# A change to a kernel

A Trainium2 kernel in raw Bass. Each change is traced through the code before it is run; then its result is given, and at the end why.

## The inputs

From the reference program:

~~~python
D_MODEL = 2048
BATCH = 1
SEQ = 256
DEPTH = 1
HEAD_DIM = 64
A_Q_HEADS = 12
A_KV_HEADS = 4
A_GROUP = A_Q_HEADS // A_KV_HEADS
WINDOW = 128
BLOCK = 128
B_HEADS = 12
C_HEADS = 4
C_HEAD_DIM = 128
MEM_TOKENS = 256
N_BRANCHES = 3
A_WIDTH = A_Q_HEADS * HEAD_DIM
A_KV_WIDTH = A_KV_HEADS * HEAD_DIM
B_WIDTH = B_HEADS * HEAD_DIM
C_WIDTH = C_HEADS * C_HEAD_DIM
EPS = 1e-6
NEG = -1e30
IN_SIZES = (A_WIDTH, A_KV_WIDTH, A_KV_WIDTH, A_WIDTH,
            B_WIDTH, B_WIDTH, B_WIDTH, B_WIDTH, B_HEADS,
            C_WIDTH, C_WIDTH,
            N_BRANCHES * D_MODEL)
IN_WIDTH = sum(IN_SIZES)
IN_OFFSETS = tuple(int(o) for o in np.cumsum(IN_SIZES)[:-1])
N_MEM = 256
CONV_WIDTH = D_MODEL // 2
CONV_K = 3
HG_HEADS = 8
HG_KEY_DIM = 128
HG_VAL_DIM = D_MODEL // 2 // HG_HEADS
HG_FWIDTH = HG_HEADS * HG_KEY_DIM
HG_VWIDTH = HG_HEADS * HG_VAL_DIM
HG_CHUNK = 64
LOG_TINY = 1e-30
MEM_HEADS = 4
MEM_HEAD_DIM = D_MODEL // 2 // MEM_HEADS
BRANCH_WIDTH = D_MODEL // 2
def setup_inputs(seed=0):
    out = dict(first_inputs(seed))
    for name, value in second_inputs(seed + 1).items():
        if name != "x":
            out[name + "_2"] = value
    return out
def setup_inputs(seed=0):
    import zlib
    import numpy as np
    out = dict(_drawn_inputs(seed))
    spreads = {}
    factors = {'norm_gain': 6.48,
     'mem_norm_gain': 8.0,
     'q_gain_a': 8.0,
     'k_gain_a': 8.0,
     'sinks_a': 54.904,
     'q_gain_b': 8.0,
     'k_gain_b': 8.0,
     'q_gain_c': 8.0,
     'k_gain_c': 8.0,
     'hg_norm_w_2': 200.0,
     'norm_mix_post_2': 104.276,
     'norm_mem_2': 200.0,
     'norm_ffn_pre_2': 77.742,
     'norm_ffn_post_2': 165.503,
     'conv_ffn_b_2': 200.0,
     'conv_mix_w_2': 4.508,
     'norm_mix_pre_2': 8.0,
     'mem_2': 2.878,
     'w_mem_kv_2': 2.872}
    for name, (base, spread) in spreads.items():
        noise = np.random.default_rng([zlib.crc32(name.encode()), seed]).standard_normal(out[name].shape)
        drawn = base * np.exp(spread * noise) if base else spread * noise
        out[name] = __import__('jax').numpy.asarray(drawn.astype(out[name].dtype))
    for name, factor in factors.items():
        out[name] = (out[name] * factor).astype(out[name].dtype)
    return out
~~~

## The kernel

This version passes the check below. Parts that the changes do not touch are left out, as marked.

~~~python
from contextlib import ExitStack
import numpy as np
import concourse.bass as bass
from concourse import mybir
F32 = mybir.dt.float32
F32R = mybir.dt.float32r
U8 = mybir.dt.uint8
ALU = mybir.AluOpType
ACT = mybir.ActivationFunctionType
AX = mybir.AxisListType.X
P = 128
D = 2048
S = 256
T = S // P
KT = D // P
NB = 512
EPS = 1e-6
# ... lines 18 to 20 left out
HD = 64
AH, AKV, AG = 12, 4, 3
BH = 12
CH, CD = 4, 128
AW, AKW, BW, CW = AH * HD, AKV * HD, BH * HD, CH * CD
# ... lines 26 to 30 left out
BR = D // 2
HH, HK = 8, 128
MH, MD = 4, 256
FF = 5632
FT = FF // P
HQ_AT, MQ_AT, G2_AT = 3 * BR, 7 * BR, 8 * BR
LOG_TINY = float(np.log(np.float32(1e-30)))
LEVELS = [1, 2, 4, 8, 16, 32, 64]
V_NORM, V_MEM, V_MIX, V_MEM2, V_FFN = (0, 0), (0, 16), (0, 32), (0, 48), (0, 64)
V_CONV, V_HG = (0, 80), (0, 104)
# ... lines 41 to 46 left out
def shape_constants():
# ... lines 48 to 51 left out
    before = own + P
# ... lines 53 to 64 left out
class Stage:
    def __init__(self, sem, name, **steps):
        self.steps = steps
        self.sems = {e: sem(f"{name}_{e}") for e in steps}
        self.place = {e: 0 for e in steps}
    def after(self, engine, step, it=0):
        n = self.steps[engine]
        return self.sems[engine], it * len(n) + n.index(step) + 1
    def mark(self, engine, step):
        n = self.steps[engine]
        assert n[self.place[engine]] == step, (n[self.place[engine]], step)
        self.place[engine] = (self.place[engine] + 1) % len(n)
        return self.sems[engine], 1
class Phase:
    def __init__(self, name, times, sizes, before):
        self.name, self.times, self.sizes, self.n = name, times, sizes, len(sizes)
# ... lines 81 to 88 left out
def plan():
# ... lines 90 to 102 left out
    phases, before = {}, None
    for name, times, sizes, blocks in spec:
        before = Phase(name, times, sizes, before)
        before.blocks = blocks
# ... lines 107 to 114 left out
):
# ... lines 116 to 121 left out
    def at(name, offset, shape, dt=F32):
        assert name not in names
        names.add(name)
        return nc.alloc_sbuf_tensor_at(name, [P, *shape], dt, offset=base + offset)
    CHUNK = 2 * NB * 4
    TK = S * 4
# ... lines 128 to 130 left out
    O_AT = CONST_AT + 11776
    W_AT = O_AT + 48 * TK
# ... lines 133 to 137 left out
    oh = at("oh", O_AT, [24, S], F32R)
    ol = at("ol", O_AT + 24 * TK, [24, S], F32R)
# ... lines 140 to 144 left out
    def const(name, shape, dt=F32):
        size = int(np.prod(shape)) * (1 if dt == U8 else 4)
        t = at(name, cursor[0], shape, dt)
        cursor[0] += (size + 31) // 32 * 32
        assert cursor[0] <= O_AT
        return t
# ... lines 151 to 166 left out
    mm = const("mm", [4])
    es = const("es", [8])
    den = const("den", [8])
    rden = const("rden", [8])
    cq = const("cq", [T, BH])
    logf = const("logf", [T, BH])
    tf = const("tf", [T, BH])
    ssk = const("ssk", [8])
    ident = kc[:, K_ID:K_ID + P]
    pa = at("pa", W_AT, [T, A_COLS])
    pb = at("pb", W_AT + 16384, [T, 4 * BW])
    pc = at("pc", W_AT + 40960, [T, 2 * CW])
    mk1 = at("mk1", W_AT + 49152, [T, 2 * CW])
    x_in = at("x_in", W_AT + 16384, [T, D])
    mem_in = [at("mem_in0", O_AT + 16 * TK, [D]), at("mem_in1", O_AT + 40 * TK, [D])]
# ... lines 182 to 217 left out
    hg = at("hg", W_AT, [4, T, BR])
# ... lines 219 to 225 left out
    d_qt = at("d_qt", O_AT + 22 * TK, [2, S])
    d_kt = at("d_kt", O_AT + 40 * TK, [2, S])
    d_p = at("d_p", O_AT + 42 * TK, [T, S])
    d_pt = at("d_pt", O_AT + 44 * TK, [T, S])
# ... lines 230 to 247 stand in the diff
    gpost = at("gpost", W_AT + 32768, [D])
    F_W = W_AT + 40960
    f_g = at("f_g", F_W, [T, NB])
# ... lines 251 to 257 left out
    tp = [ctx.enter_context(nc.psum_tensor(f"tp{n}", [P, NB], F32)) for n in range(2)]
    sc = [ctx.enter_context(nc.psum_tensor(f"sc{n}", [P, NB], F32)) for n in range(2)]
# ... lines 260 to 274 left out
        return dict(pe=[f"t{n}" for n in range(banks)], act=[f"h{n}" for n in range(banks)],
                    dve=[f"l{n}" for n in range(banks)])
    def norm_stage(name):
        s = split_steps(BANKS)
        return Stage(sem, name, pe=s["pe"], act=[f"sq{n}" for n in range(4 * T)] + ["rt"] + s["act"], dve=["ms", "e", "r", "n0", "n1"] + s["dve"])
# ... lines 280 to 282 left out
    x_norm, x2_norm = (Stage(sem, n, act=[f"sq{k}" for k in range(4 * T)] + ["rt"], dve=["ms", "e", "r"])
                       for n in ("x_norm", "x2_norm"))
# ... lines 285 to 301 left out
    ub_split = Stage(sem, "ub_split", **split_steps(3))
    me_prep = Stage(sem, "me_prep", act=["sq0", "sq1", "rt", "silu"], dve=["ms0", "ms1", "e", "r"])
    me = Stage(sem, "me", pe=["qk", "s", "pt", "o"], act=["q", "k", "p", "pt"], dve=["qn", "kn", "m", "rd", "on", "u"])
    uc_split = Stage(sem, "uc_split", **split_steps(2))
    y1_split = Stage(sem, "y1_split", **split_steps(BANKS))
    y2_split = Stage(sem, "y2_split", **split_steps(BANKS))
    sig_free = sem("sig_free")
    GATES = ("gate_a", "gate_b", "gate_c", "gate_conv", "gate_mem", "gate_hg")
    out1 = Stage(sem, "out1", dve=[f"x{n}" for n in range(4)])
# ... lines 311 to 319 stand in the diff
        if n < len(LEVELS):
            hr_dve += [f"suf{n}", f"pre{n}"]
        if n > 0:
# ... lines 323 to 330 stand in the diff
    ffs = Stage(sem, "ffs", pe=["g0", "g1", "v0", "v1"], act=["ev", "gelu", "h"],
                dve=[f"{k}" for c in range(4) for k in (f"c{c}", f"b{c}1", f"b{c}2")] + ["y", "l"])
    post2 = Stage(sem, "post2", act=["rt"], dve=[f"w{q}" for q in range(4)] + ["ms", "e", "r"] + [f"x{q}" for q in range(4)])
# ... lines 334 to 368 left out
    def positions(ph):
# ... lines 370 to 375 left out
            res.append([block, k, size, False])
            k += size
# ... lines 378 to 383 stand in the diff
        own = lambda k: k
        if name in ("a_proj", "b_proj", "conv_proj", "mq_proj", "hg_proj", "ffn_first", "ffn_up"):
# ... lines 386 to 388 left out
        if name.startswith("gate"):
            if block == 0:
                return xh, xl, own
            first = {"gate_a": 16, "gate_b": 0, "gate_c": 6, "gate_conv": 0, "gate_mem": 16, "gate_hg": 8}[name]
            return oh, ol, lambda k: first + k
        if name == "out":
            return oh, ol, lambda k: OUT_SLOTS[k]
        if name == "out_2":
            return oh, ol, lambda k: OUT2_SLOTS[k]
        if name == "mem_kv_2":
# ... lines 399 to 423 stand in the diff
        engine.drain().then_inc(phase_end, 1)
        if wait:
            engine.wait_ge(*ended(name))
# ... lines 427 to 429 left out
    def _(sp):
        def rows(dst, vec, n, landed=in_const):
            sp.dma_start(dst, vec.rearrange("(r c) -> r c", c=P) if n > 1 else vec).then_inc(landed, 16)
# ... lines 433 to 455 left out
        def load(ph, i, n=1):
# ... lines 457 to 467 left out
        ph = phases["a_proj"]
# ... lines 469 to 511 left out
    def _(pe):
        def mm(o, lhsT, rhs, start=True, stop=True):
            return nc.tensor.matmul(o, lhsT, rhs, start=start, stop=stop)
        def tr(o, in_):
            k = in_.shape[0]
            return nc.tensor.transpose(o, in_, ident[0:k, :])
        def chunk(ph, i, j, pos):
            blk, k0, size, last = pos
# ... lines 520 to 525 left out
            for kk in range(size):
                ks = place(k0 + kk)
                for t in range(T):
                    tok = slice(t * P, (t + 1) * P)
                    o = acc[pair][t][:]
                    end = last and kk == size - 1
# ... lines 532 to 535 left out
        def stream(side, ready=None):
            def body(ph, i):
                for j, pos in enumerate(positions(ph)):
                    if ready:
                        ready(i, j)
                    chunk(ph, i, j, pos)
                    side(i, j)
            return body
        nothing = lambda i, j: None
        def split(st, src, ready, n, kts=None):
            bank = tp[n % 2]
            if n >= 2:
                pe.wait_ge(*st.after("dve", f"l{n - 2}"))
            if ready:
                pe.wait_ge(*ready)
            for kk in range(2):
                for t in range(T):
                    ins = tr(bank[:, kk * S + t * P:kk * S + (t + 1) * P], src(t, (2 * n + kk) * P))
            ins.then_inc(*st.mark("pe", f"t{n}"))
# ... lines 555 to 649 left out
        def forget(i, j):
# ... lines 651 to 675 left out
            if 6 <= j < 9:
                g = j - 6
                pe.wait_ge(*fg.after("act", "p", i))
                if g >= 2:
                    pe.wait_ge(*fg.after("act", f"pt{g - 2}", i))
# ... lines 681 to 691 stand in the diff
                    pe.wait_ge(*st.after("dve", f"l{len(at_) - 1}"))
            return stream(both, have)
        pe.wait_ge(*ua_split.after("dve", "l2"))
        run(pe, "gate_a", stream(late(forget)))
        end_phase(pe, "gate_a", wait=False)
# ... lines 697 to 727 left out
        run(pe, "gate_b", stream(late(memory)),
            first=for_branch(ub_split, lambda t, c: pb[:, t, 3 * BW + c:3 * BW + c + P], fg.after("dve", "u", D // NB - 1),
                             [0, 0, 4], memory_first))
        end_phase(pe, "gate_b", wait=False)
        run(pe, "gate_c", stream(nothing),
            first=for_branch(uc_split, lambda t, c: pc[:, t, CW + c:CW + c + P], me.after("dve", "u", D // NB - 1), [0, 1], nothing))
# ... lines 734 to 748 left out
        def hg_side(i, j):
# ... lines 750 to 772 left out
            if j == 10:
# ... lines 774 to 777 left out
                ins.then_inc(*ma.mark("pe", "pt"))
            if j == 12:
                pe.wait_ge(*ma.after("act", "pt", i))
                for t in range(T):
                    for m in range(T):
# ... lines 783 to 805 stand in the diff
                    ins.then_inc(*hr.mark("pe", "d"))
                if 1 <= j < 8:
# ... lines 808 to 815 left out
                if j == 8:
                    pe.wait_ge(*hr.after("dve", "gr7", it))
                    pe.wait_ge(*hr.after("dve", "mk5", it))
                    mm(sc[0][:, 0:P], h_g[:, 0:P], h_g[:, P:S]).then_inc(*hr.mark("pe", "s7"))
                if j == 9:
                    pe.wait_ge(*hr.after("act", "off", it))
                    pe.wait_ge(*hr.after("dve", "mk6", it))
                    v = lambda t: hg[:, 2, t, bass.ds(it * HK, HK)]
                    mm(sc[1][:, 0:HK], h_sc[:, 0], v(0))
                    mm(sc[1][:, HK:2 * HK], h_off[:], v(0), stop=False)
                    mm(sc[1][:, HK:2 * HK], h_sc[:, 1], v(1), start=False).then_inc(*hr.mark("pe", "o"))
# ... lines 827 to 837 stand in the diff
        def ffn(i, at_, step):
            st, n = ("g", f_g) if step < 2 else ("v", f_v)
            h = step % 2
            pe.wait_ge(*ffs.after("act", "ev", i))
            if step >= 2:
                pe.wait_ge(*ffs.after("dve", f"b{2 * h + 1}2", i))
            for c in range(2):
                for t in range(T):
                    ins = tr(tp[h][:, c * S + t * P:c * S + (t + 1) * P], n[:, t, (2 * h + c) * P:(2 * h + c + 1) * P])
            ins.then_inc(*ffs.mark("pe", f"{st}{h}"))
# ... lines 848 to 855 stand in the diff
            ffn(FT // 4 - 1, 0, step)
        end_phase(pe, "ffn_up", wait=False)
        run(pe, "ffn_down", stream(nothing))
    @block_ctx.scalar
    def _(act):
        def go(o, in_, func=ACT.Copy, **kw):
            return nc.scalar.activation(o, in_, func, **kw)
# ... lines 863 to 867 left out
        def stream(side, skip_last=False):
            def body(ph, i):
                for j in range(ph.n):
                    c = ph.chunk(i, j + LEAD)
                    if not (skip_last and j + LEAD >= ph.n):
                        slot = (ph.c0 + j + LEAD) % RING
                        size = ph.sizes[j + LEAD] if j + LEAD < ph.n else 2
# ... lines 875 to 885 stand in the diff
            return p[0] if p[3] else None
        def split_hi(st, dst, n, gain=None):
            act.wait_ge(*st.after("pe", f"t{n}"))
            for kk in range(2):
                k = 2 * n + kk
                kw = dict(func=ACT.Identity, scale=vcol[:, gain[0], gain[1] + k:gain[1] + k + 1]) if gain else {}
# ... lines 892 to 908 left out
        def stepwise(st, dst, gain=None):
# ... lines 910 to 915 left out
        def norm_stats(st, src, bank):
            for n in range(4 * T):
                square(st, src, bank, n)
            act.wait_ge(*st.after("dve", "e"))
            go(rn[:], rn[:], ACT.Sqrt).then_inc(*st.mark("act", "rt"))
# ... lines 921 to 936 stand in the diff
                both(i, j)
# ... lines 938 to 944 stand in the diff
            convert(c, c, 2, 1)
        def a_side(i, j):
# ... lines 947 to 950 left out
        go_phase("a_proj", a_side, lambda t, i, b: pa[:, t, bass.ds(i * 2 * NB + b * NB, NB)],
                 before=scales(x_norm, lambda t: x_in[:, t], sc[1], rnx), scale=lambda b: rnx)
# ... lines 953 to 980 left out
        go_phase("b_proj", late(window), lambda t, i, b: pb[:, t, bass.ds(i * 2 * NB + b * NB, NB)], scale=lambda b: rnx,
                 peel_first=True)
# ... lines 983 to 1010 left out
        def for_branch(st, dst, at_, side, gain=None):
            def both(i, j):
                if isinstance(i, int) and i == 0 and j in at_:
                    for n in (n for n, k in enumerate(at_) if k == j):
                        split_hi(st, dst, n, gain)
                if side:
                    side(i, j)
            return both
        def gate_side(name, more=None):
# ... lines 1020 to 1033 stand in the diff
                for what, dst, bank in (("q", b_qt, tp[0]), ("k", b_kt, tp[1])):
                    act.wait_ge(*fg.after("pe", what, i))
                    kw = lambda w: dict(func=ACT.Identity, scale=gqk[0:w, 1:2]) if what == "q" else {}
                    go(dst[:, 0], bank[:, 0:S], **kw(P))
                    go(dst[0:HD, 1], bank[0:HD, S:2 * S], **kw(HD)).then_inc(*fg.mark("act", what))
# ... lines 1039 to 1054 left out
        for n, src in enumerate((pc, mk1)):
# ... lines 1056 to 1099 left out
        def hg_side(i, j):
            if j == -1:
                go(cb_st[:], cv[:, 0, :, bass.ds(i * 2 * P, 2 * P)]).then_inc(*conv.mark("act", "cb"))
            if j == 4:
                act.wait_ge(*conv.after("dve", "y", i))
                for n in range(2):
                    ins = go(oh[:, bass.ds(i * 2 + n, 1)].rearrange("p a b -> p (a b)"), v_tm[:, n])
                ins.then_inc(*conv.mark("act", "h"))
                go(d_q[:], mq[:, :, bass.ds(i * MD, MD)], ACT.Copy, scale=MD ** -0.5).then_inc(*ma.mark("act", "sq"))
                go(d_k[:], mk2[:, :, bass.ds(i * MD, MD)]).then_inc(*ma.mark("act", "sk"))
            if j == 5:
                for what, dst, bank in (("q", d_qt, tp[0]), ("k", d_kt, tp[1])):
                    act.wait_ge(*ma.after("pe", what, i))
                    go(dst[:].rearrange("p a b -> p (a b)"), bank[:]).then_inc(*ma.mark("act", what))
            if j == 8:
                act.wait_ge(*ma.after("dve", "m", i))
                for t in range(T):
                    ins = go(d_p[:, t], sc[0][:, t * S:(t + 1) * S], ACT.Exp, bias=nmax[:, t:t + 1], accum_out=den[:, t:t + 1])
                ins.then_inc(*ma.mark("act", "p"))
            if j == 10:
# ... lines 1120 to 1150 stand in the diff
                if j < 8:
                    n = j
# ... lines 1153 to 1159 stand in the diff
                    go(e[1], pre[1], ACT.Exp).then_inc(*hr.mark("act", f"er{n}"))
                if j == 8:
                    act.wait_ge(*hr.after("pe", "s7", it))
                    go(h_off[:], sc[0][:, 0:P]).then_inc(*hr.mark("act", "off"))
# ... lines 1164 to 1184 stand in the diff
            def side(i, j):
                ph = ph_of[0]
                blk = ends(ph, j)
# ... lines 1188 to 1190 left out
                if i or blk:
                    last = (i, blk - 1) if blk else (i - 1, ph.blocks - 1)
# ... lines 1193 to 1206 left out
        def ffn_ev(i, blk, ph):
            act.wait_ge(chunk_done, ph.chunk(i, KT // 2 * (blk + 1) - 1) + 1)
            for t in range(T):
                go((f_g, f_v)[blk][:, t], acc[blk][t][:], ACT.Identity, scale=rnf[:, t:t + 1]).then_inc(acc_free[blk], 1)
        def ffn_up(first, ph):
            def side(i, j):
                if not first:
                    x2_scales(i, j)
# ... lines 1215 to 1221 stand in the diff
                if j == 15:
                    ffn_ev(i, 1, ph)
                    act.drain().then_inc(*ffs.mark("act", "ev"))
# ... lines 1225 to 1239 left out
        ph_of[0] = ph = phases["ffn_down"]
        k = keep(ffe, ff)
        stream(k)(ph, 0)
        stream(k, skip_last=True)(ph, 1)
# ... lines 1244 to 1246 left out
    def _(dve):
# ... lines 1248 to 1252 left out
        def stream(side, skip_last=False):
            def body(ph, i):
                for j in range(ph.n):
                    if not (skip_last and j + LEAD >= ph.n):
                        size = ph.sizes[j + LEAD] if j + LEAD < ph.n else 2
                        convert(ph.chunk(i, j + LEAD), (ph.c0 + j + LEAD) % RING, size)
                    side(i, j)
            return body
        nothing = lambda i, j: None
        def split_lo(st, dst, hi_of, n, gain=None):
            dve.wait_ge(*st.after("act", f"h{n}"))
            for kk in range(2):
                k = 2 * n + kk
                src, h = tp[n % 2][:, kk * S:(kk + 1) * S], hi_of(k).bitcast(F32)
# ... lines 1267 to 1284 left out
        def over(ap, shape):
            return ap.unsqueeze(len(ap.shape)).to_broadcast(shape)
# ... lines 1287 to 1297 left out
        def stepwise(st, dst, hi_of, gain=None):
# ... lines 1299 to 1410 left out
        def for_branch(st, dst, hi_of, at_, side, gain=None):
            def both(i, j):
                if isinstance(i, int) and i == 0 and j in at_:
                    for n in (n for n, k in enumerate(at_) if k == j):
                        split_lo(st, dst, hi_of, n, gain)
                if side:
                    side(i, j)
            return both
        def gate_side(ph, y, first, more=None):
            def side(i, j):
                if more:
                    more(i, j)
                if j != ph.n - 1:
                    return
                dve.wait_ge(acc_free[0], 2 * ph.use(i, 0) + T)
                dve.wait_ge(chunk_done, ph.chunk(i, j) + 1)
                for t in range(T):
                    v.tensor_tensor(sig[:, t], sig[:, t], acc[1][t][:], ALU.mult).then_inc(acc_free[1], 1)
                for t in range(T):
                    dve.wait_ge(acc_free[1], 2 * ph.use(i, 1) + t + 1)
                    col = y[:, t, bass.ds(i * NB, NB)]
                    if first:
                        v.tensor_copy(col, sig[:, t]).then_inc(sig_free, 1)
                    else:
                        v.tensor_tensor(col, col, sig[:, t], ALU.add).then_inc(sig_free, 1)
            return side
        def forget(i, j):
            if j == -1:
                for what, dst, col, h0 in (("qn", b_qn, 0, 0), ("kn", b_kn, BW, BH)):
                    src = pb[:, :, bass.ds(i * AG * HD + col, AG * HD)].rearrange("p t (h d) -> p t h d", d=HD)
# ... lines 1441 to 1501 left out
        body = stream(gate_side(phases["gate_b"], y1, False, for_branch(
# ... lines 1503 to 1505 left out
        body = stream(gate_side(phases["gate_c"], y1, False, for_branch(
# ... lines 1507 to 1510 left out
        def out_side(i, j):
# ... lines 1512 to 1517 left out
            blk, _, _, last = positions(ph)[j]
# ... lines 1519 to 1538 left out
        def hg_side(i, j):
# ... lines 1540 to 1562 left out
            if j == 7:
                dve.wait_ge(*ma.after("pe", "s", i))
                v.tensor_reduce(nmax[:, 0:T], sc[0][:].rearrange("p (t m) -> p t m", t=T), AX, ALU.max, negate=True).then_inc(*ma.mark("dve", "m"))
            if j == 9:
                dve.wait_ge(*ma.after("act", "p", i))
                v.reciprocal(rden[:, 0:T], den[:, 0:T]).then_inc(*ma.mark("dve", "rd"))
            if j == 12:
                dve.wait_ge(*ma.after("pe", "o", i))
# ... lines 1571 to 1603 stand in the diff
                q = qt[:, bass.ds(it, 1)].rearrange("p a b -> p (a b)")
                if j == 0:
# ... lines 1606 to 1608 left out
                if j < 8:
# ... lines 1610 to 1617 left out
                    v.tensor_tensor(g[0], e[0], halves(h_k[:], s)[0], ALU.mult).then_inc(*hr.mark("dve", f"gl{n}"))
                    dve.wait_ge(*hr.after("act", f"er{n}", it))
                    v.tensor_tensor(g[1], e[1], halves(q, s)[1], ALU.mult).then_inc(*hr.mark("dve", f"gr{n}"))
                    if n < len(LEVELS):
                        shape = [P, S // (2 * s), s]
                        v.tensor_tensor(suf[0], suf[0], pre[1][:, :, s - 1:s].to_broadcast(shape), ALU.add).then_inc(*hr.mark("dve", f"suf{n}"))
                        dve.wait_ge(*hr.after("dve", f"suf{n}", it))
                        v.tensor_tensor(pre[1], pre[1], pre[0][:, :, s - 1:s].to_broadcast(shape), ALU.add).then_inc(*hr.mark("dve", f"pre{n}"))
# ... lines 1626 to 1656 stand in the diff
        def gain_block(st, kept, src, gain, b):
            dve.wait_ge(*kept.after("act", f"m{b}{T - 1}"))
            part = src[:, :, b * NB:(b + 1) * NB]
            v.tensor_tensor(part, part, gain[:, b * NB:(b + 1) * NB].unsqueeze(1).to_broadcast([P, T, NB]), ALU.mult).then_inc(*st.mark("dve", f"w{b}"))
        def post(st, ph, src, res):
            dve.wait_ge(acc_free[1], 2 * ph.use(ph.times - 1, ph.blocks - 1) + T)
            v.tensor_reduce(rn[:], ss4[:], AX, ALU.add).then_inc(*st.mark("dve", "ms"))
# ... lines 1664 to 1703 left out
        def ffn_lo(i):
            dve.wait_ge(*ffs.after("act", "h", i))
            k = bass.ds(i * 4, 4)
            v.tensor_tensor(fl[:, k], f_a[:], fh[:, k].bitcast(F32), ALU.subtract).then_inc(*ffs.mark("dve", "l"))
# ... lines 1708 to 1716 stand in the diff
        run(dve, "ffn_up", stream(ffn_side))
        last = FT // 4 - 1
# ... lines 1719 to 1723 left out
        ph = phases["ffn_down"]
# ... lines 1725 to 1729 left out
        stream(down_side, skip_last=True)(ph, 1)
# ... lines 1731 to 1749 left out
~~~

## The check

Each version is built for the chip and then run in the instruction-level simulator with its race detector on. The run must end, and the outputs must be finite and agree with the reference within bounds. A version can fail by a data race, a semaphore race, a deadlock, NaN or inf, wrong values, a read of memory that it has not written, or a refusal by the build. The simulator fills memory that was never written with NaN and refuses most reads of bytes that still belong to an earlier tile.

## Change 1, to the kernel above

~~~diff
--- before.py
+++ after.py
@@ -230,18 +230,13 @@
     qt = at("qt", W_AT + 32768, [HH, S])
     zt = at("zt", W_AT + 40960, [HH, S])
     H_AT, H2_AT = O_AT + 8 * TK, O_AT + 32 * TK
-    h_a = at("h_a", H_AT, [S])
-    h_l = at("h_l", H_AT + 1024, [S])
-    h_pre = at("h_pre", H_AT + 2048, [S])
-    h_suf = at("h_suf", H_AT + 3072, [S])
-    h_k = at("h_k", H_AT + 4096, [S])
-    h_e = at("h_e", H_AT + 5120, [S])
-    h_g = at("h_g", H_AT + 6144, [S])
-    h_sc = at("h_sc", H2_AT, [T, P])
-    h_off = at("h_off", H2_AT + 1024, [P])
-    h_o = at("h_o", H2_AT + 1536, [T, HK])
-    h_ls = at("h_ls", H2_AT + 2560, [S])
-    h_d = at("h_d", H2_AT + 3584, [S])
+    h_l, h_pre, h_suf, h_k, h_ls, h_d, h_kz, h_e = (
+        at(n, H_AT + TK * k, [S]) for k, n in enumerate(("h_l", "h_pre", "h_suf", "h_k", "h_ls", "h_d", "h_kz", "h_e")))
+    h_g = at("h_g", H2_AT, [S])
+    h_sc = at("h_sc", H2_AT + TK, [T, P])
+    h_off = at("h_off", H2_AT + 2 * TK, [P])
+    h_sq = at("h_sq", H2_AT + 3 * TK, [T, HK])
+    h_ss = at("h_ss", H2_AT + 4 * TK, [HH, T])
     y2 = at("y2", W_AT, [T, D])
     mix = at("mix", W_AT, [T, D])
     x2 = at("x2", W_AT + 16384, [T, D])
@@ -311,9 +306,10 @@
     conv = Stage(sem, "conv", pe=["u", "b"], act=["cb", "h"], dve=["u", "c0", "c1", "c2", "y", "l"])
     ma = Stage(sem, "ma", pe=["q", "k", "s", "pt", "o"], act=["sq", "sk", "q", "k", "p", "pt"], dve=["m", "rd", "u"])
     ym_split = Stage(sem, "ym_split", **split_steps(4))
-    hg_prep = Stage(sem, "hg_prep", pe=[f"t{n}" for n in range(8)], act=[f"t{n}" for n in range(8)] + ["silu"])
+    hg_prep = Stage(sem, "hg_prep", pe=[f"t{n}" for n in range(8)], act=[f"t{n}" for n in range(8)])
     LV = range(len(LEVELS))
-    hp = Stage(sem, "hp", act=["e1", "l1", "e2", "l2", "k"], dve=["a", "ls", "d0", "d", "lf", "lf0", "kz", "k"])
+    hp1 = Stage(sem, "hp1", act=["e1", "l1"], dve=["a"])
+    hp2 = Stage(sem, "hp2", act=["e2", "k", "l2"], dve=["ls", "d0", "d", "kz", "lf", "lf0", "k"])
     hr_dve = ["dg"]
     for n in range(len(LEVELS) + 1):
         hr_dve += [f"gl{n}", f"gr{n}"]
@@ -323,8 +319,9 @@
             hr_dve += [f"mk{n - 1}"]
     hr = Stage(
         sem, "hr", pe=["d"] + [f"s{n}" for n in LV] + ["s7", "o"],
-        act=[f"e{k}{n}" for n in range(8) for k in "lr"] + ["off", "sq0", "sq1", "rt"],
-        dve=hr_dve + ["e", "r", "on", "u"])
+        act=[f"e{k}{n}" for n in range(8) for k in "lr"] + ["off", "sq0", "sq1"],
+        dve=hr_dve + ["u"])
+    hn = Stage(sem, "hn", act=["rt"], dve=["e", "r"] + [f"n{n}" for n in range(4)])
     yb_split = Stage(sem, "yb_split", **split_steps(4))
     mixs, ffe = (Stage(sem, n, act=[f"m{b}{t}" for b in range(4) for t in range(T)]) for n in ("mixs", "ffe"))
     post1 = Stage(sem, "post1", act=["rt"], dve=[f"w{q}" for q in range(4)] + ["ms", "e", "r"] + [f"x{q}" for q in range(4)])
@@ -378,6 +375,7 @@
         for j, r in enumerate(res):
             r[3] = j + 1 == len(res) or res[j + 1][0] != r[0]
         return res
+    HEAD_PAIRS = {1: [0], 2: [1], 3: [2], 4: [3], 5: [4, 5], 6: [6, 7]}
     OUT_SLOTS = [*range(10, 24), 0, 1]
     OUT2_SLOTS = [*range(0, 8), *range(16, 24)]
     def stationary(name, block):
@@ -399,25 +397,26 @@
             return m2h, m2l, own
         return fh, fl, own
     block_ctx = ctx.enter_context(nc.Block())
-    def run(engine, name, body, first=None, last=None):
+    def run(engine, name, body, first=None, last=None, lasts=1):
         ph = phases[name]
         begin, end = 0, ph.times
         if first or ph.c0 == 0:
             (first or body)(ph, 0)
             begin = 1
         if last:
-            end -= 1
+            end -= lasts
         if end - begin == 1:
             body(ph, begin)
         elif end > begin:
             with engine.Fori(begin, end) as i:
                 body(ph, i)
         if last:
-            last(ph, end)
+            for i in range(end, ph.times):
+                last(ph, i)
     def late(side):
         return lambda i, j: side(i, j - 1)
     ENDS = ["a_proj", "b_proj", "c_proj", "gate_a", "gate_b", "gate_c", "out", "mem_kv_2", "conv_proj",
-            "mq_proj", "hg_proj", "hg_prep", "gate_conv", "gate_mem", "gate_hg", "out_2", "ffn_up"]
+            "mq_proj", "hg_proj", "gate_conv", "gate_mem", "gate_hg", "out_2", "ffn_up"]
     def ended(name):
         return phase_end, 3 * (ENDS.index(name) + 1)
     def end_phase(engine, name, wait=True):
@@ -681,11 +680,11 @@
                 for b in range(3):
                     ins = tr(tp[g % 2][:, b * P:(b + 1) * P], b_s[:, g, b])
                 ins.then_inc(*fg.mark("pe", f"pt{g}"))
-        def for_branch(st, src, ready, at_, side):
+        def for_branch(st, src, ready, at_, side, ready_of=None):
             def both(i, j):
                 if j in at_:
                     for n in (n for n, k in enumerate(at_) if k == j):
-                        split(st, src, ready, n)
+                        split(st, src, ready_of(n) if ready_of else ready, n)
                 side(i, j)
             def have(i, j):
                 if j == KT // 2:
@@ -783,23 +782,30 @@
                         ins = mm(sc[1][:, t * MD:(t + 1) * MD], d_pt[:, m, t * P:(t + 1) * P],
                                  mv2[:, m, bass.ds(i * MD, MD)], start=(m == 0), stop=(m == T - 1))
                 ins.then_inc(*ma.mark("pe", "o"))
-        run(pe, "hg_proj", stream(late(hg_side)))
+        def hg_all(i, j):
+            hg_side(i, j - 1)
+            if not isinstance(i, int):
+                return
+            for n in HEAD_PAIRS.get(j, []):
+                if n >= 2:
+                    pe.wait_ge(*hg_prep.after("act", f"t{n - 2}"))
+                else:
+                    pe.wait_ge(*ma.after("dve", "u", i - 1))
+                    pe.wait_ge(*ma.after("act", "p", i - 1))
+                for h in range(2):
+                    for t in range(T):
+                        c = (2 * (n % 4) + h) * HK
+                        ins = tr(sc[n % 2][:, h * S + t * P:h * S + (t + 1) * P], hg[:, n // 4, t, c:c + P])
+                ins.then_inc(*hg_prep.mark("pe", f"t{n}"))
+            if j == 7:
+                pe.wait_ge(*hg_prep.after("act", "t7"))
+        run(pe, "hg_proj", stream(hg_all), last=stream(hg_all))
         end_phase(pe, "hg_proj", wait=False)
-        pe.wait_ge(*ma.after("dve", "u", HH // 2 - 1))
-        for n in range(8):
-            if n >= 2:
-                pe.wait_ge(*hg_prep.after("act", f"t{n - 2}"))
-            for h in range(2):
-                for t in range(T):
-                    c = (2 * (n % 4) + h) * HK
-                    ins = tr(sc[n % 2][:, h * S + t * P:h * S + (t + 1) * P], hg[:, n // 4, t, c:c + P])
-            ins.then_inc(*hg_prep.mark("pe", f"t{n}"))
-        end_phase(pe, "hg_prep", wait=False)
         def recur(first):
             def side(i, j):
                 it = i + first
                 if j == 0:
-                    pe.wait_ge(*hp.after("dve", "k", it))
+                    pe.wait_ge(*hp2.after("dve", "k", it))
                     for t in range(T):
                         ins = mm(sc[0][:, t * P:(t + 1) * P], h_k[:, t * P:(t + 1) * P],
                                  qt[:, bass.ds(it, 1), t * P:(t + 1) * P].rearrange("p a b -> p (a b)"))
@@ -827,11 +833,11 @@
             return side
         run(pe, "gate_conv", stream(recur(0)))
         end_phase(pe, "gate_conv", wait=False)
-        run(pe, "gate_mem", stream(recur(4)), last=stream(recur(4)),
+        run(pe, "gate_mem", stream(recur(4)), last=stream(recur(4)), lasts=2,
             first=for_branch(ym_split, lambda t, c: mq[:, t, c:c + P], ma.after("dve", "u", HH // 2 - 1), [0, 1, 2, 3], recur(4)))
         end_phase(pe, "gate_mem", wait=False)
         run(pe, "gate_hg", stream(nothing),
-            first=for_branch(yb_split, lambda t, c: hg[:, 3, t, c:c + P], hr.after("dve", "u", HH - 1), [0, 1, 2, 3], nothing))
+            first=for_branch(yb_split, lambda t, c: hg[:, 3, t, c:c + P], None, [2, 3, 4, 5], nothing, lambda n: hn.after("dve", f"n{n}")))
         end_phase(pe, "gate_hg", wait=False)
         run(pe, "out_2", stepwise(y2_split, lambda t, c: y2[:, t, c:c + P], lambda n: gate_used("gate_hg", n // 2), nothing))
         end_phase(pe, "out_2", wait=False)
@@ -848,8 +854,8 @@
         def ffn_side(i, j):
             if j in (0, 1):
                 ffn(i, j, j)
-            if j in (3, 4):
-                ffn(i, j, j - 1)
+            if j in (4, 5):
+                ffn(i, j, j - 2)
         run(pe, "ffn_first", stepwise(x2_split, lambda t, c: x2[:, t, c:c + P], lambda n: post1.after("dve", f"x{n // 2}"), nothing))
         run(pe, "ffn_up", stream(ffn_side))
         for step in range(4):
@@ -875,11 +881,11 @@
                         convert(c, slot, size, i * (ph.n // RING) + ((ph.c0 + j + LEAD) // RING + 1))
                     side(i, j)
             return body
-        def evacuate(ph, i, blk, dst, scale=None):
+        def evacuate(ph, i, blk, dst, scale=None, func=None):
             j = max(k for k, p in enumerate(positions(ph)) if p[0] == blk)
             act.wait_ge(chunk_done, ph.chunk(i, j) + 1)
             for t in range(T):
-                kw = dict(func=ACT.Identity, scale=scale[:, t:t + 1]) if scale is not None else {}
+                kw = dict(func=ACT.Identity, scale=scale[:, t:t + 1]) if scale is not None else dict(func=func) if func else {}
                 go(dst(t), acc[blk % 2][t][:], **kw).then_inc(acc_free[blk % 2], 1)
         def ends(ph, j):
             p = positions(ph)[j]
@@ -921,16 +927,17 @@
         def head_root(st, n):
             act.wait_ge(*st.after("dve", "e"))
             go(ssh[:, :, 0:n], ssh[:, :, 0:n], ACT.Sqrt).then_inc(*st.mark("act", "rt"))
-        def into(dst, scale):
+        def into(dst, scale, func):
             def side(i, j):
                 blk = ends(ph_of[0], j)
                 if blk is not None:
-                    evacuate(ph_of[0], i, blk, lambda t: dst(t, i, blk), scale(blk))
+                    evacuate(ph_of[0], i, blk, lambda t: dst(t, i, blk), scale(blk), func(i))
             return side
         ph_of = [None]
-        def go_phase(name, side=None, dst=None, skip_last=False, peel_first=False, peel_last=False, before=None, scale=lambda b: None):
+        def go_phase(name, side=None, dst=None, skip_last=False, peel_first=False, peel_last=0, before=None, scale=lambda b: None,
+                     func=lambda i: None):
             ph_of[0] = phases[name]
-            both = into(dst, scale) if dst else (lambda i, j: None)
+            both = into(dst, scale, func) if dst else (lambda i, j: None)
             def all_(i, j):
                 if before:
                     before(i, j)
@@ -938,7 +945,7 @@
                 if side:
                     side(i, j)
             body = stream(all_, skip_last)
-            run(act, name, body, first=body if peel_first else None, last=body if peel_last else None)
+            run(act, name, body, first=body if peel_first else None, last=body if peel_last else None, lasts=peel_last)
         act.wait_ge(*setup.after("dve", "vn"))
         x_hi = stepwise(x_split, lambda k: xh[:, k], V_NORM)
         for c in range(LEAD):
@@ -1020,14 +1027,14 @@
             gates_before = GATES.index(name) * (D // NB)
             def side(i, j):
                 ph = ph_of[0]
+                if more:
+                    more(i, j)
                 if j == KT // 2 - 1:
                     act.wait_ge(chunk_done, ph.chunk(i, j) + 1)
                     act.wait_ge(sig_free, i * T + (1 + T * gates_before))
                     for t in range(T):
                         kw = dict(scale=rnx[:, t:t + 1]) if name in ("gate_a", "gate_b", "gate_c") else {}
                         go(sig[:, t], acc[0][t][:], ACT.Sigmoid, **kw).then_inc(acc_free[0], 1)
-                if more:
-                    more(i, j)
             return side
         def forget(i, j):
             if j == 0:
@@ -1120,31 +1127,48 @@
                 act.wait_ge(*ma.after("pe", "pt", i))
                 go(d_pt[:].rearrange("p a b -> p (a b)"), tp[0][:]).then_inc(*ma.mark("act", "pt"))
         act.wait_ge(out_x1, 16)
-        go_phase("hg_proj", late(hg_side), lambda t, i, b: hg[:, i, t, b * NB:(b + 1) * NB])
+        def gates_first(it, step):
+            if step == "e1":
+                act.wait_ge(*hp1.after("dve", "a", it))
+                go(h_l[:], h_l[:], ACT.Exp, scale=-1.0).then_inc(*hp1.mark("act", "e1"))
+            else:
+                act.wait_ge(*hp1.after("act", "e1", it))
+                go(h_l[:], h_l[:], ACT.Ln, bias=1.0).then_inc(*hp1.mark("act", "l1"))
+        def gates_second(it, step):
+            if step == "e2":
+                act.wait_ge(*hp2.after("dve", "d", it))
+                go(h_d[:], h_d[:], ACT.Exp, scale=-1.0).then_inc(*hp2.mark("act", "e2"))
+            elif step == "k":
+                act.wait_ge(*hp2.after("dve", "kz", it))
+                go(h_kz[:], h_kz[:], ACT.Exp).then_inc(*hp2.mark("act", "k"))
+            else:
+                act.wait_ge(*hp2.after("act", "e2", it))
+                go(h_d[:], h_d[:], ACT.Ln, bias=1.0).then_inc(*hp2.mark("act", "l2"))
+        def hg_all(i, j):
+            hg_side(i, j - 1)
+            if not isinstance(i, int):
+                return
+            for n in HEAD_PAIRS.get(j, []):
+                if n == 0:
+                    act.wait_ge(*conv.after("dve", "u", i))
+                act.wait_ge(*hg_prep.after("pe", f"t{n}"))
+                dst = (qt if n < 4 else zt)[:, 2 * (n % 4):2 * (n % 4) + 2].rearrange("p a b -> p (a b)")
+                go(dst, sc[n % 2][:], ACT.Silu if n < 4 else ACT.Copy).then_inc(*hg_prep.mark("act", f"t{n}"))
+            if j == 10:
+                gates_first(0, "e1")
+                gates_first(0, "l1")
+            if j == 12:
+                for step in ("e2", "k", "l2"):
+                    gates_second(0, step)
+            if j == 14:
+                gates_first(1, "e1")
+                gates_first(1, "l1")
+        go_phase("hg_proj", hg_all, lambda t, i, b: hg[:, i, t, b * NB:(b + 1) * NB], peel_last=1,
+                 func=lambda i: ACT.Silu if isinstance(i, int) else None)
         end_phase(act, "hg_proj")
-        for n in range(8):
-            act.wait_ge(*hg_prep.after("pe", f"t{n}"))
-            dst = (qt if n < 4 else zt)[:, 2 * (n % 4):2 * (n % 4) + 2].rearrange("p a b -> p (a b)")
-            go(dst, sc[n % 2][:], ACT.Silu if n < 4 else ACT.Copy).then_inc(*hg_prep.mark("act", f"t{n}"))
-        go(hg[:, 3], hg[:, 3], ACT.Silu).then_inc(*hg_prep.mark("act", "silu"))
-        end_phase(act, "hg_prep")
         def halves(tensor, s):
             v = tensor.rearrange("p (n two s) -> p n two s", two=2, s=s)
             return v[:, :, 0], v[:, :, 1]
-        def gates_of(it, j):
-            if j == 8:
-                act.wait_ge(*hp.after("dve", "a", it))
-                go(h_l[:], h_a[:], ACT.Exp, scale=-1.0).then_inc(*hp.mark("act", "e1"))
-                act.wait_ge(*hp.after("act", "e1", it))
-                go(h_l[:], h_l[:], ACT.Ln, bias=1.0).then_inc(*hp.mark("act", "l1"))
-            if j == 9:
-                act.wait_ge(*hp.after("dve", "d", it))
-                go(h_d[:], h_d[:], ACT.Exp, scale=-1.0).then_inc(*hp.mark("act", "e2"))
-                act.wait_ge(*hp.after("act", "e2", it))
-                go(h_d[:], h_d[:], ACT.Ln, bias=1.0).then_inc(*hp.mark("act", "l2"))
-            if j == 10:
-                act.wait_ge(*hp.after("dve", "kz", it))
-                go(h_k[:], h_k[:], ACT.Exp).then_inc(*hp.mark("act", "k"))
         def recur(first):
             def side(i, j):
                 it = i + first
@@ -1153,7 +1177,7 @@
                     s = (LEVELS + [P])[n]
                     e, pre, suf = halves(h_e[:], s), halves(h_pre[:], s), halves(h_suf[:], s)
                     if n == 0:
-                        act.wait_ge(*hp.after("dve", "lf0", it))
+                        act.wait_ge(*hp2.after("dve", "lf0", it))
                     else:
                         act.wait_ge(*hr.after("dve", f"pre{n - 1}", it))
                     go(e[0], suf[0], ACT.Exp).then_inc(*hr.mark("act", f"el{n}"))
@@ -1164,21 +1188,30 @@
                 if j == 9:
                     act.wait_ge(*hr.after("pe", "o", it))
                     for t in range(T):
-                        go(h_e[:, 0:HK], sc[1][:, t * HK:(t + 1) * HK], ACT.Square, accum_out=ssk[:, t:t + 1]).then_inc(*hr.mark("act", f"sq{t}"))
-                        act.wait_ge(*hr.after("act", f"sq{t}", it))
-                    act.wait_ge(*hr.after("dve", "e", it))
-                    go(ssk[:, 0:T], ssk[:, 0:T], ACT.Sqrt).then_inc(*hr.mark("act", "rt"))
-                if not (isinstance(it, int) and it == HH - 1):
-                    gates_of(it + 1, j)
+                        go(h_sq[:, t], sc[1][:, t * HK:(t + 1) * HK], ACT.Square,
+                           accum_out=h_ss[:, bass.ds(it, 1), t:t + 1].rearrange("p a b -> p (a b)")).then_inc(*hr.mark("act", f"sq{t}"))
+                after = lambda n: not (isinstance(it, int) and it + n >= HH)
+                if j == 3 and after(2):
+                    gates_first(it + 2, "e1")
+                if j == 4 and after(1):
+                    gates_second(it + 1, "e2")
+                if j == 5 and after(1):
+                    gates_second(it + 1, "k")
+                if j == 8 and after(1):
+                    gates_second(it + 1, "l2")
+                if j == 8 and after(2):
+                    gates_first(it + 2, "l1")
             return side
-        for j in range(8, 11):
-            gates_of(0, j)
         go_phase("gate_conv", gate_side("gate_conv", recur(0)))
         end_phase(act, "gate_conv")
         go_phase("gate_mem", gate_side("gate_mem", for_branch(ym_split, lambda k: oh[:, 16 + k], [0, 1, 2, 3], recur(4))),
-                 peel_first=True, peel_last=True)
+                 peel_first=True, peel_last=2)
         end_phase(act, "gate_mem")
-        go_phase("gate_hg", gate_side("gate_hg", for_branch(yb_split, lambda k: oh[:, 8 + k], [0, 1, 2, 3], None, V_HG)), peel_first=True)
+        def norm_heads(i, j):
+            if isinstance(i, int) and j == 0:
+                act.wait_ge(*hn.after("dve", "e"))
+                go(h_ss[:], h_ss[:], ACT.Sqrt).then_inc(*hn.mark("act", "rt"))
+        go_phase("gate_hg", gate_side("gate_hg", for_branch(yb_split, lambda k: oh[:, 8 + k], [2, 3, 4, 5], norm_heads, V_HG)), peel_first=True)
         end_phase(act, "gate_hg", wait=False)
         y2_hi = stepwise(y2_split, lambda k: oh[:, OUT2_SLOTS[k]])
         def keep(st, dst):
@@ -1215,7 +1248,7 @@
                     x2_hi(i, j)
                 if first and j == 3:
                     ffn_act(i)
-                if first and j == 6:
+                if first and j == 7:
                     ffn_hi(i)
                 if j == 7:
                     ffn_ev(i, 0, ph)
@@ -1571,33 +1604,44 @@
                 dve.wait_ge(*ma.after("dve", "rd", i))
                 v.tensor_tensor(mq[:, :, bass.ds(i * MD, MD)], sc[1][:].rearrange("p (t d) -> p t d", t=T),
                                 over(rden[:, 0:T], [P, T, MD]), ALU.mult).then_inc(*ma.mark("dve", "u"))
-        run(dve, "hg_proj", stream(late(hg_side)))
-        end_phase(dve, "hg_proj")
-        end_phase(dve, "hg_prep")
         def halves(tensor, s):
             w = tensor.rearrange("p (n two s) -> p n two s", two=2, s=s)
             return w[:, :, 0], w[:, :, 1]
-        def gates_of(it, j):
+        def gates_first(it):
             z = zt[:, bass.ds(it, 1)].rearrange("p a b -> p (a b)")
-            if j == 8:
-                v.scalar_tensor_tensor(h_a[:], z, -1.0, z, ALU.mult, ALU.max).then_inc(*hp.mark("dve", "a"))
+            v.scalar_tensor_tensor(h_l[:], z, -1.0, z, ALU.mult, ALU.max).then_inc(*hp1.mark("dve", "a"))
+        def gates_second(it):
+            z = zt[:, bass.ds(it, 1)].rearrange("p a b -> p (a b)")
+            dve.wait_ge(*hp1.after("act", "l1", it))
+            v.scalar_tensor_tensor(h_ls[:], z, 0.0, h_l[:], ALU.min, ALU.subtract).then_inc(*hp2.mark("dve", "ls"))
+            dve.wait_ge(*hp2.after("dve", "ls", it))
+            v.tensor_scalar(h_d[:], h_ls[:], LOG_TINY, None, ALU.subtract).then_inc(*hp2.mark("dve", "d0"))
+            dve.wait_ge(*hp2.after("dve", "d0", it))
+            v.scalar_tensor_tensor(h_d[:], h_d[:], -1.0, h_d[:], ALU.mult, ALU.max).then_inc(*hp2.mark("dve", "d"))
+            v.tensor_tensor(h_kz[:], h_ls[:], z, ALU.subtract).then_inc(*hp2.mark("dve", "kz"))
+        def gates_third(it):
+            dve.wait_ge(*hp2.after("act", "l2", it))
+            v.scalar_tensor_tensor(h_pre[:], h_ls[:], LOG_TINY, h_d[:], ALU.max, ALU.add).then_inc(*hp2.mark("dve", "lf"))
+            dve.wait_ge(*hp2.after("dve", "lf", it))
+            v.memset(h_suf[:], 0.0)
+            v.tensor_scalar(h_pre[:], h_pre[:], 0.0, None, ALU.min).then_inc(*hp2.mark("dve", "lf0"))
+            v.tensor_scalar(h_k[:], h_kz[:], 1e-30, HK ** -0.5, ALU.subtract, ALU.mult).then_inc(*hp2.mark("dve", "k"))
+        def hg_all(i, j):
+            hg_side(i, j - 1)
+            if not isinstance(i, int):
+                return
             if j == 9:
-                dve.wait_ge(*hp.after("act", "l1", it))
-                v.scalar_tensor_tensor(h_ls[:], z, 0.0, h_l[:], ALU.min, ALU.subtract).then_inc(*hp.mark("dve", "ls"))
-                dve.wait_ge(*hp.after("dve", "ls", it))
-                v.tensor_scalar(h_d[:], h_ls[:], LOG_TINY, None, ALU.subtract).then_inc(*hp.mark("dve", "d0"))
-                dve.wait_ge(*hp.after("dve", "d0", it))
-                v.scalar_tensor_tensor(h_d[:], h_d[:], -1.0, h_d[:], ALU.mult, ALU.max).then_inc(*hp.mark("dve", "d"))
-            if j == 10:
-                dve.wait_ge(*hp.after("act", "l2", it))
-                v.scalar_tensor_tensor(h_pre[:], h_ls[:], LOG_TINY, h_d[:], ALU.max, ALU.add).then_inc(*hp.mark("dve", "lf"))
-                dve.wait_ge(*hp.after("dve", "lf", it))
-                v.memset(h_suf[:], 0.0)
-                v.tensor_scalar(h_pre[:], h_pre[:], 0.0, None, ALU.min).then_inc(*hp.mark("dve", "lf0"))
-                v.tensor_tensor(h_k[:], h_ls[:], z, ALU.subtract).then_inc(*hp.mark("dve", "kz"))
+                dve.wait_ge(*hg_prep.after("act", "t7"))
+                dve.wait_ge(*ma.after("pe", "k", i))
+                gates_first(0)
             if j == 11:
-                dve.wait_ge(*hp.after("act", "k", it))
-                v.tensor_scalar(h_k[:], h_k[:], 1e-30, HK ** -0.5, ALU.subtract, ALU.mult).then_inc(*hp.mark("dve", "k"))
+                gates_second(0)
+            if j == 13:
+                gates_first(1)
+                gates_third(0)
+        body = stream(hg_all)
+        run(dve, "hg_proj", body, last=body)
+        end_phase(dve, "hg_proj")
         def recur(first):
             def side(i, j):
                 it = i + first
@@ -1626,31 +1670,40 @@
                     if n >= 1:
                         v.copy_predicated(h_sc[:], lmask[:, n - 1].unsqueeze(1).to_broadcast([P, T, P]),
                                           sc[n % 2][:, 0:T * P].rearrange("p (t k) -> p t k", t=T)).then_inc(*hr.mark("dve", f"mk{n - 1}"))
+                after = lambda n: not (isinstance(it, int) and it + n >= HH)
+                if j == 1 and after(1):
+                    gates_second(it + 1)
+                if j == 2 and after(2):
+                    gates_first(it + 2)
                 if j == 9:
                     dve.wait_ge(*hr.after("act", "sq1", it))
-                    v.tensor_scalar(ssk[:, 0:T], ssk[:, 0:T], 1.0 / HK, EPS, ALU.mult, ALU.add).then_inc(*hr.mark("dve", "e"))
-                    dve.wait_ge(*hr.after("act", "rt", it))
-                    v.reciprocal(ssk[:, 0:T], ssk[:, 0:T]).then_inc(*hr.mark("dve", "r"))
-                    dve.wait_ge(*hr.after("dve", "r", it))
-                    o = sc[1][:, 0:T * HK].rearrange("p (t d) -> p t d", t=T)
-                    v.tensor_tensor(h_o[:], o, over(ssk[:, 0:T], [P, T, HK]), ALU.mult).then_inc(*hr.mark("dve", "on"))
-                    dve.wait_ge(*hr.after("dve", "on", it))
                     u = hg[:, 3, :, bass.ds(it * HK, HK)]
-                    v.tensor_tensor(u, h_o[:], u, ALU.mult).then_inc(*hr.mark("dve", "u"))
-                if not (isinstance(it, int) and it == HH - 1):
-                    gates_of(it + 1, j)
+                    v.tensor_tensor(u, sc[1][:, 0:T * HK].rearrange("p (t d) -> p t d", t=T), u, ALU.mult).then_inc(*hr.mark("dve", "u"))
+                if j == 10 and after(1):
+                    gates_third(it + 1)
             return side
-        for j in range(8, 12):
-            gates_of(0, j)
         dve.wait_ge(sig_free, 1)
         run(dve, "gate_conv", stream(gate_side(phases["gate_conv"], y2, True, recur(0))))
         end_phase(dve, "gate_conv")
         body = stream(gate_side(phases["gate_mem"], y2, False, for_branch(
             ym_split, lambda k: ol[:, 16 + k], lambda k: oh[:, 16 + k], [0, 1, 2, 3], recur(4))))
-        run(dve, "gate_mem", body, first=body, last=body)
+        run(dve, "gate_mem", body, first=body, last=body, lasts=2)
         end_phase(dve, "gate_mem")
+        def norm_heads(i, j):
+            if not isinstance(i, int):
+                return
+            if j == 0:
+                v.tensor_scalar(h_ss[:], h_ss[:], 1.0 / HK, EPS, ALU.mult, ALU.add).then_inc(*hn.mark("dve", "e"))
+                dve.wait_ge(*hn.after("act", "rt"))
+                v.reciprocal(h_ss[:], h_ss[:]).then_inc(*hn.mark("dve", "r"))
+                dve.wait_ge(*hn.after("dve", "r"))
+            if 1 <= j < 5:
+                n = j - 1
+                u = hg[:, 3, :, n * 2 * HK:(n + 1) * 2 * HK].rearrange("p t (h d) -> p t h d", d=HK)
+                r = h_ss[:, 2 * n:2 * n + 2].rearrange("p h t -> p t h")
+                v.tensor_tensor(u, u, over(r, [P, T, 2, HK]), ALU.mult).then_inc(*hn.mark("dve", f"n{n}"))
         body = stream(gate_side(phases["gate_hg"], y2, False, for_branch(
-            yb_split, lambda k: ol[:, 8 + k], lambda k: oh[:, 8 + k], [0, 1, 2, 3], None, V_HG)))
+            yb_split, lambda k: ol[:, 8 + k], lambda k: oh[:, 8 + k], [2, 3, 4, 5], norm_heads, V_HG)))
         run(dve, "gate_hg", body, first=body)
         end_phase(dve, "gate_hg", wait=False)
         y2_lo = stepwise(y2_split, lambda k: ol[:, OUT2_SLOTS[k]], lambda k: oh[:, OUT2_SLOTS[k]])
@@ -1708,9 +1761,9 @@
         def ffn_side(i, j):
             if j in (1, 2):
                 ffn_conv(i, j - 1)
-            if j == 5:
+            if j == 6:
                 ffn_mul(i)
-            if j == 6:
+            if j == 7:
                 ffn_lo(i)
         run(dve, "ffn_first", stream(first_side))
         dve.wait_ge(out_x2, 16)
~~~

### Trace

1. The hunks, in order:
   - H tensors: eight names at `H_AT + TK*k`; `h_g`, `h_sc`, `h_off`, `h_sq`, `h_ss` at `H2_AT` plus 0 to 4 TK.
   - Stages: `hg_prep` loses "silu"; `hp` becomes `hp1` and `hp2`; `hr` loses "rt", "e", "r", "on"; `hn` is new.
   - `HEAD_PAIRS` is added, `run` gains `lasts`, and "hg_prep" leaves `ENDS`.
   - PE: `for_branch` gains `ready_of`; head transposes move into the last `hg_proj` trip through `sc`; the `gate_hg` splits move to j = 2 to 5; `ffn` steps move to j 4 and 5.
   - ACT: `evacuate` gains `func`; `more` goes ahead of the sigmoid; gates for head 0, and e1 and l1 for head 1, move into `hg_proj`; squares sum into `h_ss`; `norm_heads` takes the root; `ffn_hi` moves to j 7.
   - DVE: gates in three parts; unnormalised `u` in `recur`; `norm_heads` scales four head pairs; `ffn_mul` and `ffn_lo` move to j 6 and 7.

2. `run` and its trip counts. `gate_mem` has four trips. `first` gives i = 0; `lasts=2` makes end 2; end - begin is 1, so `body(ph, 1)`; then `last` gives 2 and 3. All are Python ints, so `it` is 4, 5, 6, 7 and `after` drops heads 8 and 9. For `hg_proj`, trips 0 to 2 run in `Fori` and trip 3 is an int on PE, ACT (`peel_last=1`) and DVE. The three engines agree.

3. Phase counting: "hg_prep" is removed from `ENDS`, and its `end_phase` calls go on all three engines, so `3 * (index + 1)` stays consistent.

4. Head transposes in trip 3. PE reads `hg[:, 0]` and `hg[:, 1]`, evacuated by ACT in trips 0 and 1. Are those writes ordered? `pe.wait_ge(*ma.after("act", "p", i - 1))` waits for an ACT increment of trip 2, issued after both evacuations; the Trainium skill calls ScalarE's queue strict FIFO. `sc[0]` and `sc[1]` then alternate: pair n waits for `t{n-2}`, and `if j == 7` waits for t7. The `qt` and `zt` targets follow `conv.after("dve", "u", i)`. The tensors of lines 219 to 225 are left out, so their aliasing cannot be checked.

5. The gate chains. DVE "a" (j 9), ACT e1 and l1 (10), DVE ls, d0, d, kz (11), ACT e2, k, l2 (12), DVE lf, lf0, k (13): this matches the `hp1` and `hp2` mark orders. In `recur`, head it+1 has ls at j 1, e2 at 4, k at 5, l2 at 8, lf at 10. Head it+2 has "a" at 2, e1 at 3, l1 at 8. `h_l` is overwritten at j 2 after `gates_second` read it at j 1 on DVE. `h_pre` is written at j 10, after ACT's er7 was awaited by DVE. `gates_third` reads `h_kz` after waiting for l2, which follows "k" on ACT's semaphore. No cycle appears, and every head from 0 to 7 gets each step once.

6. `h_ss` writers. ACT's square writes `h_ss[it, t]` through `accum_out`; 8 heads times 2 columns are all written before `norm_heads`. DVE waits for sq1 in each head before "u", so "e" at j 0 of `gate_hg` has its input; ACT waits for "e" before the root, and DVE for "rt" and "r". That opening closes.

7. Does `h_ss` survive until its last reader? Its address is `H2_AT + 4 * TK`, with `H2_AT` = `O_AT + 32 * TK`, hence `O_AT + 36 * TK`, bytes 0 to 63. `ol` starts at `O_AT + 24 * TK` with slots of S*4 = 1024 bytes, so `h_ss` is the start of `ol` slot 12. The `gate_hg` split on DVE targets `ol[:, 8 + k]`, and k = 2n + kk. Slot 12 is k = 4, that is n = 2, kk = 0. With `[2, 3, 4, 5]`, n = 2 runs at j = 4.

8. Running DVE through `gate_hg`, trip 0. `for_branch` calls `split_lo` first and `side` afterwards:
   - j 0: e, r. j 1: n0 reads `h_ss[:, 0:2]`.
   - j 2: split_lo 0 (slots 8, 9), then n1. j 3: split_lo 1 (slots 10, 11), then n2.
   - j 4: split_lo 2 writes slots 12 and 13, then n3 reads `h_ss[:, 6:8]`, bytes 48 to 63 of slot 12.

   The fourth pair's read thus comes after the overwrite in issue order. Can split_lo 2 be held back until n3? No: it waits for ACT h2, which waits for PE t2, which waits for `hn` n2 from j 3. Only PE split 3 needs n3. The overwrite happens on every run.

9. Is the write to slot 12 even ordered with the read? Between split_lo 2 and n3 no wait is issued: `norm_heads` has waits at j 0 only. The stage has a single DVE mark per split, `l{n}`, and nothing on DVE waits for l2 before n3. Part of `split_lo` is left out, but its one mark comes with the end of the split. The Trainium skill warns that VectorE's DRAIN does not make a same-engine read after write safe without a semaphore. The kernel itself puts such waits between dependent DVE operations, for example `dve.wait_ge(*hn.after("dve", "r"))`. This is therefore an unordered write and read of the same SBUF bytes.

10. The values, if nothing objected: n3 would multiply heads 6 and 7 by low-part residues of the split in place of reciprocal norms, so those columns would be wrong as well.

11. Remaining places. `oh` slots 8 to 15 overlay `h_l` to `h_e`, whose last readers finish before the drained end of `gate_mem`. `h_g`, `h_sc`, `h_off` and `h_sq` overlay `ol` slots 8 to 11, also dead by then. Only `h_ss` lives into `gate_hg`. Moving `more` ahead of the sigmoid changes ACT order at j = 7 only. The ffn moves keep their order: PE v0 and v1 at 4 and 5, DVE multiply at 6, ACT hi and DVE low at 7.

12. Forecast: the fault that stands is `h_ss` under `ol` slot 12. It is met on every schedule, first as a DVE write with no wait before the DVE read of the same bytes, which a race detector should report. The corrupted norm of heads 6 and 7 is the second face of it and the likely result if same-engine order were accepted.

Verdict before the run: it fails with a data race (chance of passing: 4 in 100).

### Result

The version read memory that it had not written, or went out of bounds.

~~~text
RuntimeError: Attempt to read data for sbuf tensor h_ss_152 (id: 109) accessed memory that's potentially conflicting with
  - ol_55 (line 125, 
~~~

## Trying a fix

Steps 7 to 9 found this fault. The message's `h_ss` is the tensor at `O_AT + 36 * TK`, and its `ol`, made by `at` (line 125), has slot 12 there. The read is likely n3 at j = 4, after `split_lo` 2; the message is cut after "line 125".

~~~diff
--- before.py
+++ after.py
@@ -838,5 +838,5 @@
         end_phase(pe, "gate_mem", wait=False)
         run(pe, "gate_hg", stream(nothing),
-            first=for_branch(yb_split, lambda t, c: hg[:, 3, t, c:c + P], None, [2, 3, 4, 5], nothing, lambda n: hn.after("dve", f"n{n}")))
+            first=for_branch(yb_split, lambda t, c: hg[:, 3, t, c:c + P], None, [2, 3, 4, 5], nothing, lambda n: hn.after("dve", f"n{min(n + 1, 3)}")))
         end_phase(pe, "gate_hg", wait=False)
         run(pe, "out_2", stepwise(y2_split, lambda t, c: y2[:, t, c:c + P], lambda n: gate_used("gate_hg", n // 2), nothing))
@@ -1698,6 +1698,6 @@
                 v.reciprocal(h_ss[:], h_ss[:]).then_inc(*hn.mark("dve", "r"))
                 dve.wait_ge(*hn.after("dve", "r"))
-            if 1 <= j < 5:
-                n = j - 1
+            if j < 4:
+                n = j
                 u = hg[:, 3, :, n * 2 * HK:(n + 1) * 2 * HK].rearrange("p t (h d) -> p t h d", d=HK)
                 r = h_ss[:, 2 * n:2 * n + 2].rearrange("p h t -> p t h")
~~~

The four scalings now run at j = 0 to 3, so n3 reads `h_ss` before `split_lo` 2 at j = 4. PE split 2 waits for n3, and its chain through ACT orders the overwrite too. Every PE wait names a DVE step of an earlier j, so no cycle appears, and the mark order stays. The risk is a left-out overlap, or an accumulator output that the simulator counts as a read of `h_ss`. Chance of passing: 77 in 100.

The patched version passed the check.

The pass confirms that running the four scalings at j = 0 to 3 puts the last read of `h_ss` ahead of `split_lo` 2; the patched version was not run on a chip. It cures the fault and undoes nothing of the change. The PE hunk was not tested alone; it makes splits 0 to 2 wait for one pair more than they read, and only split 2's extra wait bears on `h_ss`. Later split trips on all three engines are another place.

## Why change 1 failed

The rule that decides is the checker's, in "The check": most reads of bytes that now belong to another tensor are refused when they come through the old name, and this VectorE read is one of them. Before the change `ssk` was a `const` below `O_AT` and each head was normalised inside `recur`, so no norm sums lived on into `gate_hg`.

A chip would be harmed too (not run): the code issues the overwrite first, so heads 6 and 7 would most likely be scaled by split residues.

The trace in hindsight. Steps 7 and 8 hold. Step 9 went wrong in its use: "This is therefore an unordered write and read of the same SBUF bytes", and step 12 took it to be met "first as a DVE write with no wait before the DVE read". That the race detector would speak before the memory check was assumed without support. The check's own text says the simulator "refuses most reads of bytes that still belong to an earlier tile", and here the read comes through the name that did not write last. That pointed to the memory check.

Step 10 let the run go on to wrong values "if nothing objected", and never considered this check. Step 9's warning about a missing semaphore between VectorE instructions is correct in itself, but a wait between the split and the read would not have saved the data. The patched version puts the read before the split instead.

To carry over. When a change keeps a value alive into a later phase, compute its byte range against every tensor that phase writes, and compare the last read with the first overwrite. When two names share the bytes, expect the refusal of a read through the stale name, since a wait alone would not restore the data.
